# A change to a kernel

A Trainium2 kernel in raw Bass. Each change is traced through the code before it is run; then its result is given, and at the end why.

## The inputs

From the reference program:

~~~python
D_MODEL = 1024
BATCH = 1
SEQ = 512
DEPTH = 1
CHUNK = 64
MEM_LEN = 256
CONV_DIM = D_MODEL
CONV_WIDTH = 3
SB_HEADS = 16
SB_HEAD_DIM = 64
SB_DIM = SB_HEADS * SB_HEAD_DIM
SB_BLOCK = 128
X_HEADS = 4
X_HEAD_DIM = 256
X_DIM = X_HEADS * X_HEAD_DIM
N_BRANCH = 3
D_FF = 4 * D_MODEL
EPS = 1e-6
IN_SPLITS = [CONV_DIM, CONV_DIM, CONV_DIM, SB_DIM, SB_DIM, SB_DIM, X_DIM, N_BRANCH * D_MODEL]
IN_COLS = int(sum(IN_SPLITS))
DEPTH_2 = 2
HEAD_DIM = 64
H_A = D_MODEL // (2 * HEAD_DIM)
A_PREV_CHUNKS = 8
MAX_REL_DIST = 256
H_B = D_MODEL // (2 * HEAD_DIM)
H_B_KV = H_B // 4
B_WINDOW = 128
B_PREV_CHUNKS = B_WINDOW // CHUNK
ATTN_PROJ = 3 * H_A * HEAD_DIM + H_B * HEAD_DIM + 2 * H_B_KV * HEAD_DIM
D_INNER = 2 * D_MODEL
SSM_HEAD_DIM = 64
SSM_HEADS = D_INNER // SSM_HEAD_DIM
SSM_GROUPS = 4
SSM_STATE = 128
SSM_CONV = 4
SSD_CHUNK = 64
SSM_CONV_CH = D_INNER + 2 * SSM_GROUPS * SSM_STATE
SSM_PROJ = D_INNER + SSM_CONV_CH + SSM_HEADS
FFN_CONV = 3
def setup_inputs(seed=0):
    out = dict(first_inputs(seed))
    for name, value in second_inputs(seed + 1).items():
        if name != "x":
            out[name + "_2"] = value
    return out
def setup_inputs(seed=0):
    import zlib
    import numpy as np
    out = dict(_drawn_inputs(seed))
    spreads = {}
    factors = {'g_mem': 8.0,
     'q_norm_g': 8.0,
     'k_norm_g': 8.0,
     'g_mlp': 2.67,
     'relpos_table_2': 114.864,
     'q_norm_a_2': 26.733,
     'k_norm_a_2': 25.725,
     'q_norm_b_2': 25.92,
     'k_norm_b_2': 27.817,
     'sinks_2': 7.637,
     'ssm_conv_b_2': 20.656,
     'ffn_conv_b_2': 32.77,
     'norm_ffn_2': 8.0,
     'ssm_a_log_2': 25.368,
     'ssm_d_2': 26.99,
     'ssm_norm_2': 43.091,
     'ssm_dt_bias_2': 6.883}
    for name, (base, spread) in spreads.items():
        noise = np.random.default_rng([zlib.crc32(name.encode()), seed]).standard_normal(out[name].shape)
        drawn = base * np.exp(spread * noise) if base else spread * noise
        out[name] = __import__('jax').numpy.asarray(drawn.astype(out[name].dtype))
    for name, factor in factors.items():
        out[name] = (out[name] * factor).astype(out[name].dtype)
    return out
~~~

## The kernel

This version passes the check below. Parts that the changes do not touch are left out, as marked.

~~~python
from contextlib import ExitStack
import concourse.bass as bass
from concourse import mybir
F32 = mybir.dt.float32
F32R = mybir.dt.float32r
ALU = mybir.AluOpType
ACT = mybir.ActivationFunctionType
AX = mybir.AxisListType
P = 128
SEQ = 512
D = 1024
MEM = 256
KD = D // P
TB = SEQ // P
EPS = 1e-6
BIG = 1e30
SB_HEADS, SB_DIM = 16, 64
X_HEADS, X_DIM = 4, 256
FF1 = 4096
A_HEADS = B_HEADS = 8
B_KV = 2
HD = 64
SSM_G, SSM_N, SSM_HEADS, SSM_P = 4, 128, 32, 64
# ... lines 24 to 53 left out
    def did(self, ins, sem=None):
        s = sem or self.step
        ins.then_inc(s, 1)
        self.count[s.name] = self.count.get(s.name, 0) + 1
        self.open[s.name] = (s, self.count[s.name])
    def sync(self):
        for s, v in self.open.values():
            self.eng.wait_ge(s, v)
        self.open = {}
def two_block_kernel(nc, dram, out):
    ctx = ExitStack()
    with ctx:
        def sem(name):
            return ctx.enter_context(nc.semaphore(name))
# ... lines 68 to 106 left out
        small = place("small", [64])
# ... lines 108 to 111 left out
        ident_r = place("ident_r", [P], F32R)
        neg_later_r = place("neg_later_r", [P], F32R)
        neg_ones_r = place("neg_ones_r", [P], F32R)
        neg_future_r = place("neg_future_r", [P], F32R)
# ... lines 116 to 124 left out
        SBW = 1280
        sb_e = at("sb_e", b_off, [SBW])
        sb_sp = [at(f"sb_sp{i}", b_off + (1 + i) * 5120, [SBW]) for i in range(2)]
        sb_sp_lo = [at(f"sb_sp_lo{i}", b_off + (1 + i) * 5120, [SBW], F32R) for i in range(2)]
        sb_sp_hi = [at("sb_sp_hi0", b_off + 5 * 5120, [SBW], F32R), at("sb_sp_hi1", xw_off, [SBW], F32R)]
# ... lines 130 to 142 left out
        strip = at("strip", d_off + 16384, [A_HEADS, SEQ])
# ... lines 144 to 163 left out
        def col(name, i=0, n=1):
            return par[:, PAR[name] + i:PAR[name] + i + n]
        def const(name, n=P):
            return con[:, CON[name]:CON[name] + n]
        ident = const("ident")
        bank = [ctx.enter_context(nc.psum_tensor(f"bank{i}", [P, SEQ], F32)) for i in range(8)]
        units, tiles, stage = [], [], {}
        def add_tile(w, c0, k0, kt, width=P):
# ... lines 172 to 191 left out
        for part in (3, 4, 5):
# ... lines 193 to 205 left out
        for half in range(FF1 // P // MLP_HALF):
# ... lines 207 to 239 left out
        for i in range(KD):
            add_tile(dram["ssm_w_out_2"], i * P, 0, 2 * KD)
        ffn_plan(1)
        begin("end")
        NU = len(units)
        def last_unit(t):
# ... lines 246 to 252 stand in the diff
        strip_flipped, strip_turned = sem("strip_flipped"), sem("strip_turned")
        unit_loaded = [sem(f"unit_loaded{i}") for i in range(RAW)]
        hi_ready = sem("hi_ready")
        lo_ready = sem("lo_ready")
        unit_used = sem("unit_used")
        pe_step, dve_step, act_step = sem("pe_step"), sem("dve_step"), sem("act_step")
        op_hi_done = sem("op_hi_done")
        op_ready = sem("op_ready")
        src_ready = sem("src_ready")
        sq_in, sq_ready, sq_used, ss_added, ss_summed = sem("sq_in"), sem("sq_ready"), sem("sq_used"), sem("ss_added"), sem("ss_summed")
        r0_ready, rstd_ready = sem("r0_ready"), sem("rstd_ready")
        sig_in, sig_ready = sem("sig_in"), sem("sig_ready")
        vT_ready, v_turned, v_tok_ready = sem("vT_ready"), sem("v_turned"), sem("v_tok_ready")
        sb_scored, sb_abs_done, sb_exp_ready, sb_sp_ready = sem("sb_scored"), sem("sb_abs_done"), sem("sb_exp_ready"), sem("sb_sp_ready")
        sb_hi_ready, sb_lo_ready = sem("sb_hi_ready"), sem("sb_lo_ready")
        sb_summed, sb_a_ready, sb_pv_done, sb_o_read = sem("sb_summed"), sem("sb_a_ready"), sem("sb_pv_done"), sem("sb_o_read")
        xk_ready, xq_ready = sem("xk_ready"), sem("xq_ready")
# ... lines 270 to 272 left out
        at_scored, at_biased, at_max_ready, at_exp_ready, at_p_ready = sem("at_scored"), sem("at_biased"), sem("at_max_ready"), sem("at_exp_ready"), sem("at_p_ready")
# ... lines 274 to 282 left out
        SQUARES_BEFORE_ATTN = 4 * KD + 2 * KD
# ... lines 284 to 291 left out
        A_SCORES = ((3, 0, 4, 0, 0), (2, 0, 3, 1, 0), (0, 0, 1, 1, 384), (1, 0, 2, 2, 0))
        B_SCORES = ((1, 0, 2, 0, 0), (2, 1, 2, 0, 256), (3, 2, 2, 1, 0), (0, 0, 1, 1, 256))
# ... lines 294 to 296 left out
        SB_OFF = (0, 512, 1024, 896)
        SB_BANK = ((0, 0), (1, 0), (2, 0), (1, 384))
        block = ctx.enter_context(nc.Block())
        @block.sync
        def _(sp):
# ... lines 302 to 308 stand in the diff
                sp.dma_start(raw[u % RAW][:, 0:n, 0:width], rows).then_inc(unit_loaded[u % RAW], 16)
                if u == tiles[stage["sb_out"]][0] + 4:
                    sp.wait_ge(sb_a_ready, 3 * SB_HEADS)
                    sp.wait_ge(sb_pv_done, SB_HEADS)
                    sp.dma_start(memx[:, :, :], dram["memT"]).then_inc(mem_in, 16)
                if u == tiles[stage["up0"]][0] + 4:
                    E = dram["rel"]
                    sp.wait_ge(strip_zone_free, 1)
                    sp.dma_start(strip[:, :, :], bass.AP(E.tensor, 0, [[1, P], [STRIP_E, A_HEADS], [1, SEQ]])).then_inc(strip_in, 16)
            for k in range(KD):
                sp.wait_ge(out_ready, k + 1)
                sp.dma_start(out[:, k, :], x[:, k, :]).then_inc(stored, 16)
            sp.wait_ge(stored, 16 * KD)
        @block.tensor
        def _(pe):
            lane = Lane(pe, pe_step)
            seen = {"op": 0, "sum": 0, "added": 0, "sq": SQUARES_BEFORE_ATTN}
            def tile(t, op, gen, n=SEQ):
                u0, nu, kt, width = tiles[t]
                dst = bank[t % 4][0:width, 0:n]
                for j in range(nu):
                    u = u0 + j
                    pe.wait_ge(lo_ready, u + 1)
                    for k in range(units[u][1]):
# ... lines 333 to 338 left out
                        pe.matmul(dst, wh, op[0][:, kk, 0:n], start=(kk == 0), stop=False)
                        pe.matmul(dst, wh, op[1][:, kk, 0:n], start=False, stop=False)
                        mm = pe.matmul(dst, wl, op[0][:, kk, 0:n], start=False, stop=(kk == kt - 1))
                    mm.then_inc(unit_used, 1)
            def head_norm_sum(k):
# ... lines 344 to 350 stand in the diff
                seen["sum"] += 1
# ... lines 352 to 358 stand in the diff
                if free_n > 0:
                    pe.wait_ge(free, free_n)
                for i, s in enumerate(srcs):
                    mm = pe.transpose(dst[:, i * P:(i + 1) * P], s, ident)
                mm.then_inc(done, 1)
# ... lines 364 to 386 left out
            def sb_scores(h):
# ... lines 388 to 390 left out
                for kb in range(TB):
                    b, c = SB_BANK[kb]
                    mm = pe.matmul(bank[s + b][:, c:c + SEQ - kb * P], kT[r:r + HD, j, kb * P:(kb + 1) * P],
                                   qT[r:r + HD, j, kb * P:SEQ], start=(c == 0), stop=False, skip_group_check=True)
# ... lines 395 to 411 stand in the diff
                if h >= 2:
                    pe.wait_ge(sb_o_read, h - 1)
                dst = bank[3 + 4 * (h % 2)]
                for kb in range(TB):
                    n = SEQ - kb * P
                    mm = pe.matmul(dst[0:HD, kb * P:SEQ], v_tok[:, kb, h * HD:(h + 1) * HD], sb_a[h % 2][:, SB_OFF[kb]:SB_OFF[kb] + n],
                                   start=(kb == 0), stop=(kb == TB - 1))
# ... lines 419 to 425 stand in the diff
                    sb_scores(h + 1)
                sb_sums(h)
                if h >= 1:
                    sb_values(h - 1)
            sb_values(SB_HEADS - 1)
            pe.wait_ge(sb_o_read, SB_HEADS)
# ... lines 432 to 453 left out
            def x_scores(h):
                if h >= 1:
                    pe.wait_ge(x_exp_ready, TB * h)
                for qb in range(TB):
                    for d in range(2):
                        mm = pe.matmul(bank[qb // 2][:, (qb % 2) * MEM:(qb % 2 + 1) * MEM], xq[:, 2 * h + d, qb * P:(qb + 1) * P],
# ... lines 460 to 462 left out
            for h in range(X_HEADS):
# ... lines 464 to 473 left out
                for d in range(2):
# ... lines 475 to 477 left out
                    for kb in range(2):
                        mm = pe.matmul(bank[5 + d][:, :], xv_tok[:, kb, n * P:(n + 1) * P], x_pT[:, kb, :], start=(kb == 0), stop=(kb == 1))
# ... lines 480 to 487 left out
            for half in range(FF1 // P // MLP_HALF):
# ... lines 489 to 493 left out
                if half == 0:
                    pe.wait_ge(strip_in, 16)
                    for h in range(A_HEADS):
                        if h >= 2:
                            pe.wait_ge(strip_turned, h - 1)
                        pe.matmul(bank[5 + h % 2][:, :], const("flip"), strip[:, h, :], start=True, stop=True).then_inc(strip_flipped, 1)
# ... lines 500 to 512 left out
                    vi += 1
            turn_v(vi, TB)
            vi += 1
# ... lines 516 to 522 stand in the diff
                if h < A_HEADS:
                    q, k = qk2[r:r + HD, h // 2, :], qk2[r:r + HD, AW + h // 2, :]
                else:
                    q, k = qk2[r:r + HD, 2 * AW + (h - A_HEADS) // 2, :], kb2[r:r + HD, (h - A_HEADS) // (B_HEADS // B_KV), :]
                if h:
                    pe.wait_ge(at_biased, h)
                for qb, k0, nk, b, c in A_SCORES if h < A_HEADS else B_SCORES:
# ... lines 530 to 539 stand in the diff
                        mm = pe.transpose(bank[3 + tb][:, tc:tc + P], at_s[h % 2][:, o:o + P], ident)
                mm.then_inc(at_turned, 1)
            def at_values(h):
# ... lines 543 to 545 left out
                for kb, q0, nq, b, c in sorted(A_TURNED if h < A_HEADS else B_TURNED):
# ... lines 547 to 551 left out
                    mm = pe.matmul(bank[6 + h % 2][0:HD, q0 * P:(q0 + nq) * P], v, at_pT[h % 2][:, b * SEQ + c:b * SEQ + c + nq * P],
                                   start=(kb == 0), stop=(kb == TB - 1), skip_group_check=True)
                mm.then_inc(at_pv_done, 1)
# ... lines 555 to 576 left out
            for g in range(SSM_G):
# ... lines 578 to 588 left out
                for j in range(len(SSM_ORDER)):
# ... lines 590 to 601 left out
                    if j == 4:
# ... lines 603 to 605 left out
                        for c in range(TB):
                            mm = pe.matmul(bank[7][:, c * P:(c + 1) * P], bT[:, c * P:(c + 1) * P], cT[:, c * P:(c + 1) * P], start=True, stop=True)
# ... lines 608 to 612 left out
                def head_row(h):
# ... lines 614 to 617 left out
                    pe.matmul(bank[4 - n % 2][:, :], sel, dt_acsT[0:SSM_HEADS, :], start=True, stop=False, skip_group_check=True).then_inc(row_done, 1)
                def head_mask(h):
# ... lines 620 to 622 left out
                    pe.matmul(bank[4 - n % 2][:, :], ident_r[:, :], mask, start=False, stop=True, skip_group_check=True).then_inc(row_masked, 1)
                def head_out(h):
# ... lines 625 to 629 left out
                    for c in range(TB):
                        dst = bank[5 + n % 2][0:SSM_P, c * P:(c + 1) * P]
                        mm = pe.matmul(dst, x_tok[:, c, h * SSM_P:(h + 1) * SSM_P], ssm_S[n % 3][:, c * P:(c + 1) * P], start=True, stop=(c == 0))
# ... lines 633 to 639 stand in the diff
                pe.wait_ge(x_tok_ready, bank_x + 5)
                pe.wait_ge(cb_ready, g + 1)
                pe.wait_ge(xw_ready, (g + 1) * TPG)
# ... lines 643 to 656 left out
                tile(t + i, opY, "ssm")
            ffn(1, "x6", "ffn1")
        @block.scalar
        def _(act):
            lane = Lane(act, act_step)
            n_ = {"src": 0, "sq": 0, "used": 0, "norm": 0, "sig": 0, "v": 0, "sq_in": 0, "hi": 0}
            act.preload_act_table_set("natural_log_exp_and_others")
            def split(u):
                if u >= NU:
                    return
                _, kt, width = units[u]
                act.wait_ge(unit_loaded[u % RAW], 16 * (u // RAW + 1))
# ... lines 669 to 675 stand in the diff
            def high(dst, source, ready=None, ready_n=None):
                if ready is None:
                    n_["src"] += 1
                    act.wait_ge(src_ready, n_["src"])
                else:
                    act.wait_ge(ready, ready_n)
                act.activation(dst, source, ACT.Copy).then_inc(op_hi_done, 1)
            def square(source, m):
                if m == 0 and n_["norm"]:
                    act.wait_ge(rstd_ready, n_["norm"])
                if m >= 2:
                    act.wait_ge(sq_used, n_["used"] + m - 1)
                n = source.shape[-1]
                act.activation(sq[m % 2][:, 0:n], source, ACT.Square).then_inc(sq_ready, 1)
            def root(n, count, width):
# ... lines 691 to 696 stand in the diff
                lane.sync()
                act.activation(norm_r[:, 0:n], norm_ln[:, 0:n], ACT.Exp, scale=-0.5).then_inc(r0_ready, 1)
            def prepare(k, gain, source=None, dst=opA, first=False):
                if source is None:
                    if not first:
                        n_["src"] += 1
                        act.wait_ge(src_ready, n_["src"])
                    source = x[:, k, :]
                act.activation(dst[0][:, k, :], source, ACT.Copy, scale=gain).then_inc(op_hi_done, 1)
                square(source, k)
            def gate():
                n_["sig"] += 1
                act.wait_ge(sig_in, n_["sig"])
# ... lines 710 to 719 left out
            def v_out(dst, blocks):
                n = n_["v"]
                n_["v"] += 1
                act.wait_ge(v_turned, n + 1)
                act.activation(dst, bank[5 + n % 2][:, 0:blocks * P].rearrange("p (b c) -> p b c", c=P), ACT.Copy).then_inc(v_tok_ready, 1)
            act.wait_ge(params_in, 32)
            split(0)
# ... lines 727 to 734 stand in the diff
            for i in range(KD):
                for j in range(3):
                    ahead(t + 3 * i + j)
# ... lines 738 to 740 left out
            for i in range(3 * KD):
                ahead(t + i)
                if i > 2 * KD:
                    v_out(v_tok[:, :, (i - 1 - 2 * KD) * P:(i - 2 * KD) * P], TB)
            v_out(v_tok[:, :, (KD - 1) * P:KD * P], TB)
            SPANS = ((0, 0, 512), (1, 512, 512), (2, 1024, 256))
# ... lines 747 to 753 stand in the diff
                for b, c, w in SPANS:
                    lane.did(act.activation(sb_e[:, c:c + w], sb_e[:, c:c + w], ACT.Exp, scale=-1.0))
                lane.sync()
                for b, c, w in SPANS:
                    act.activation(sb_e[:, c:c + w], sb_e[:, c:c + w], ACT.Ln, bias=1.0).then_inc(sb_exp_ready, 1)
            def sb_weights(h):
# ... lines 760 to 762 left out
                for b, c, w in SPANS:
                    act.activation(sb_a[h % 2][:, c:c + w], bank[4 * (h % 2) + b][:, 0:w], ACT.Exp).then_inc(sb_a_ready, 1)
            def sb_high(h):
# ... lines 766 to 783 stand in the diff
            for k in range(KD):
                prepare(k, col("g_mem", k), memx[:, k, :], opM)
            root(MEM, KD, D)
            t = stage["mem_kv"]
            for i in range(2 * KD):
                ahead(t + i)
                if i < KD:
                    n_["sq_in"] += 1
                    act.wait_ge(sq_in, n_["sq_in"])
# ... lines 793 to 806 left out
            XS = float(X_DIM) ** -0.5
            def x_exp(h):
# ... lines 809 to 812 left out
                for qb in range(TB):
                    act.activation(x_p[h % 2][:, qb, :], bank[qb // 2][:, (qb % 2) * MEM:(qb % 2 + 1) * MEM], ACT.Exp,
                                   bias=small[:, o + TB + qb:o + TB + qb + 1], scale=XS,
                                   accum_out=small[:, o + 2 * TB + qb:o + 2 * TB + qb + 1]).then_inc(x_exp_ready, 1)
            x_exp(0)
            for h in range(X_HEADS):
                for kb in range(2):
                    act.wait_ge(x_turned, 2 * h + kb + 1)
                    if h:
                        act.wait_ge(x_pv_done, 2 * h)
                    act.activation(x_pT[:, kb, :], bank[2 + kb][:, :], ACT.Copy).then_inc(x_pT_ready, 1)
# ... lines 824 to 828 left out
            def residual(name, gain=None, width_g=None):
                t = stage[name]
                for i in range(KD):
                    ahead(t + i)
# ... lines 833 to 838 stand in the diff
                t = stage[f"up{half}"]
                for i in range(MLP_HALF):
                    ahead(t + i)
                    high(hid1[0][:, i, :], src[:, :])
                if half == 0:
                    for h in range(A_HEADS):
                        act.wait_ge(strip_flipped, h + 1)
                        act.activation(strip[:, h, :], bank[5 + h % 2][:, :], ACT.Copy).then_inc(strip_turned, 1)
                residual(f"down{half}", ("norm_mix_2", 0) if half else None)
            t = stage["attn_in"]
            for i in range(4 * AW + 2):
                ahead(t + i)
                if i <= 3 * AW:
                    n_["sq_in"] += 1
                    act.wait_ge(sq_in, n_["sq_in"])
                    if i >= 2:
                        act.wait_ge(ss_summed, n_["norm"])
                    act.activation(sq[i % 2][:, :], qk2[:, i, :] if i < 3 * AW else src[:, :], ACT.Square).then_inc(sq_ready, 1)
                if 1 <= i <= 3 * AW + 1:
                    root(SEQ, 1, HD)
# ... lines 859 to 861 left out
            v_out(vb_tok[:, :, :], TB)
            AH = A_HEADS + B_HEADS
# ... lines 864 to 877 stand in the diff
                    act.wait_ge(at_pv_done, h - 1)
                spans = A_SPANS if h < A_HEADS else B_SPANS
                for b, n in spans:
                    ins = act.activation(at_pT[h % 2][:, b * SEQ:b * SEQ + n], bank[3 + b][:, 0:n], ACT.Copy)
                    if b == len(spans) - 1:
                        ins.then_inc(at_pT_ready, 1)
                    else:
# ... lines 885 to 894 stand in the diff
                t = stage[f"ffn_in{layer}"]
                for i in range(KF2):
                    ahead(t + 2 * i)
                    gate()
                    ahead(t + 2 * i + 1)
                    high(hid2[0][:, i, :], src[:, :])
                act.preload_act_table_set("natural_log_exp_and_others")
                residual(f"ffn_out{layer}", after)
# ... lines 903 to 908 stand in the diff
            lane.sync()
            act.activation(dt_e[0:S32, :], dt_e[0:S32, :], ACT.Exp, scale=-1.0).then_inc(dt_exp, 1)
# ... lines 911 to 913 left out
            for c in range(TB):
                act.activation(dt_wT[0:S32, c * P:(c + 1) * P], dt_acsT[0:S32, c * P:(c + 1) * P], ACT.Exp,
                               bias=dt_acsT[0:S32, c * P + P - 1:c * P + P], scale=-1.0).then_inc(dt_w, 1)
            xt = [0]
            def x_out_tok(dst):
# ... lines 919 to 921 left out
                act.activation(dst, bank[5 + n % 2][:, :].rearrange("p (b c) -> p b c", c=P), ACT.Copy).then_inc(x_tok_ready, 1)
            for g in range(SSM_G):
                t = stage[f"ssm{g}"]
                for j, (kind, i) in enumerate(SSM_ORDER):
# ... lines 926 to 932 left out
                    if j == 2:
                        x_out_tok(b_tok[:, :, :])
                        if g == 0:
                            act.wait_ge(dt_turned, 1)
                            n = TB * S32
                            act.activation(dt_tok[:, 0, :, :].rearrange("p b c -> p (b c)"), bank[7][:, 0:n], ACT.Copy, scale=-1.0).then_inc(dt_tok_ready, 1)
                            act.activation(dt_tok[:, 1:3, :, :].rearrange("p a b c -> p (a b c)"), bank[7][:, n:3 * n], ACT.Copy).then_inc(dt_tok_ready, 1)
                            act.activation(e_last[:, :, :].rearrange("p b c -> p (b c)"), bank[7][:, 3 * n:], ACT.Exp).then_inc(dt_tok_ready, 1)
                    if j in (4, 6, 8):
# ... lines 942 to 947 stand in the diff
                    act.wait_ge(row_done, n + 1)
                    if n >= 3:
                        act.wait_ge(y_done, n - 2)
                    act.activation(ssm_E[n % 3][:, :], row[:, :], ACT.Exp).then_inc(e_ready, 1)
                    act.wait_ge(row_masked, n + 1)
                    for c in range(TB):
                        cc = slice(c * P, (c + 1) * P)
                        ins = act.activation(ssm_S[n % 3][:, cc], row[:, cc], ACT.Exp, bias=dt_tok[:, 0, c, n:n + 1])
                        if c == TB - 1:
                            ins.then_inc(s_ready, 1)
# ... lines 958 to 973 left out
        def _(dve):
            lane = Lane(dve, dve_step)
            did, sync = lane.did, lane.sync
            n_ = {"hi": 0, "sq": 0, "norm": 0, "sig": 0, "v": 0}
            V = nc.vector
            def split(u):
                if u >= NU:
                    return
                _, kt, width = units[u]
# ... lines 983 to 989 stand in the diff
                    split(u + 2)
            def arrive(t, n=SEQ):
                dve.wait_ge(unit_used, last_unit(t) + 1)
                return bank[t % 4][0:tiles[t][3], 0:n]
            def low(dst, source, gain=None):
                n_["hi"] += 1
                dve.wait_ge(op_hi_done, n_["hi"])
# ... lines 997 to 1003 left out
            def add_square(m, count, n=SEQ):
                n_["sq"] += 1
                dve.wait_ge(sq_ready, n_["sq"])
# ... lines 1007 to 1012 left out
            def norm(dst, n, width):
# ... lines 1014 to 1064 left out
            did(V.memset(pad[:, 0:3], 0.0))
            dve.wait_ge(params_in, 32)
            split(0)
# ... lines 1068 to 1075 stand in the diff
            t = stage["conv"]
            for i in range(KD):
                ahead(t + 3 * i)
                did(V.tensor_tensor(tmp2[:, :], arrive(t + 3 * i), R, ALU.mult))
                ahead(t + 3 * i + 1)
# ... lines 1081 to 1099 left out
            sync()
            SPANS = ((0, 0, 512), (1, 512, 512), (2, 1024, 256))
            def sb_softplus(h):
# ... lines 1103 to 1122 stand in the diff
                sync()
                did(V.tensor_copy(src[r:r + HD, :], bank[3 + 4 * (h % 2)][0:HD, :]), sb_o_read)
                if h % 2:
                    low(pair(opC, h // 2), src[:, :])
            sb_softplus(0)
            sb_low(0)
# ... lines 1129 to 1138 stand in the diff
            for k in range(KD):
                low(pair(opM, k), memx[:, k, :], col("g_mem", k))
                add_square(k, KD, MEM)
            RM = rstd_m[:, :]
            norm(RM, MEM, D)
            def head_norm(dst, k, n, r, name, ready=None):
# ... lines 1145 to 1172 left out
            def x_share(h):
# ... lines 1174 to 1177 left out
                for qb in range(TB):
                    ins = V.tensor_scalar(x_p[h % 2][:, qb, :], x_p[h % 2][:, qb, :], small[:, o + 3 * TB + qb:o + 3 * TB + qb + 1], None, ALU.mult)
# ... lines 1180 to 1198 left out
            def residual(name, prep=None, result=False):
                t = stage[name]
                def finish(k):
                    low(pair(opA, k), x[:, k, :], col(prep[0], prep[1] + k))
                    add_square(k, KD)
                for i in range(KD):
                    ahead(t + i)
                    did(V.tensor_tensor(x[:, i, :], x[:, i, :], arrive(t + i), ALU.add), *((src_ready,) if prep else (out_ready,) if result else ()))
                    if prep and i:
# ... lines 1208 to 1213 stand in the diff
                t = stage[f"up{half}"]
                for i in range(MLP_HALF):
                    ahead(t + i)
                    did(V.tensor_tensor(tmp[:, :], arrive(t + i), R, ALU.mult))
# ... lines 1218 to 1226 stand in the diff
                if i > 3 * AW:
                    v_in(t + i, R, SEQ)
                else:
                    did(V.tensor_tensor(qk2[:, i, :] if i < 3 * AW else src[:, :], arrive(t + i), R, ALU.mult), sq_in)
                    n_["sq"] += 1
# ... lines 1232 to 1242 left out
            AH = A_HEADS + B_HEADS
            def at_max(h):
                o = 32 * (h % 2)
                s_ = at_s[h % 2]
# ... lines 1247 to 1250 left out
                rows = A_SCORES if h < A_HEADS else B_SCORES
                for qb, _, nk, b, c in rows:
                    w = nk * P
                    part, ps = s_[:, b * SEQ + c:b * SEQ + c + w], bank[b][:, c:c + w]
                    if h < A_HEADS:
                        ins = V.tensor_tensor(part, ps, strip[:, h, SEQ - w:SEQ], ALU.add)
                    else:
                        dist = con[:, CON["dist_b"] + 2 * P - w:CON["dist_b"] + 2 * P]
                        ins = V.scalar_tensor_tensor(part, dist, 2.0 ** (-8.0 * (h - A_HEADS + 1) / B_HEADS), ps, ALU.mult, ALU.add)
# ... lines 1260 to 1269 left out
                    did(V.tensor_scalar(small[:, o + TB:o + 2 * TB], small[:, o:o + TB], col("sinks_2", h - A_HEADS), -1.0, ALU.max, ALU.mult), at_max_ready)
                else:
                    did(V.tensor_scalar(small[:, o + TB:o + 2 * TB], small[:, o:o + TB], -1.0, None, ALU.mult), at_max_ready)
            def at_out(h):
                r = HD * (h % 2)
                dve.wait_ge(at_pv_done, h + 1)
                sync()
                did(V.tensor_copy(src[r:r + HD, :], bank[6 + h % 2][0:HD, :]), at_o_read)
                if h % 2:
# ... lines 1279 to 1300 stand in the diff
            for h in range(AH):
                if h + 1 < AH:
                    at_share(h + 1)
                if h + 2 < AH:
# ... lines 1305 to 1325 left out
            ahead(t)
            e, v, u, lnu, dtT = dt_e[0:S32, :], dt_m[0:S32, :], dt_d[0:S32, :], dt_wT[0:S32, :], dt_dtT[0:S32, :]
# ... lines 1328 to 1333 stand in the diff
            sync()
            did(V.tensor_scalar(u, u, -1.0, None, ALU.add))
# ... lines 1336 to 1353 left out
                did(V.tensor_tensor_scan(dt_acsT[0:S32, cc], const("ones")[0:S32, :], u[:, cc], 0.0, ALU.mult, ALU.add), dt_acs)
# ... lines 1355 to 1365 left out
            for g in range(SSM_G):
                t = stage[f"ssm{g}"]
                for j, (kind, i) in enumerate(SSM_ORDER):
# ... lines 1369 to 1378 left out
                    dst = {"b": bT[:, :], "c": cT[:, :], "x": xs[:, i, :]}[kind]
# ... lines 1380 to 1383 left out
                    did(V.tensor_tensor(dst, tmp[:, :], sig[:, :], ALU.mult), xs_ready)
                    if j == 2 and g:
                        norm(z_rstd[:, :], SEQ, SSM_IN // SSM_G)
                    if j == 5:
                        dve.wait_ge(cb_done, g + 1)
# ... lines 1389 to 1394 stand in the diff
                    if c == 0:
                        did(V.tensor_copy(state[:, 0, :], bank[5][:, :]), state_ready)
                    else:
                        d = e_last[:, c, h0:h0 + HPG].rearrange("p (h o) -> p h o", o=1).to_broadcast([P, HPG, SSM_P])
                        s_ = state[:, c, :]
# ... lines 1400 to 1482 left out
    seen = (m // HD <= i // HD + 2) & (m // HD >= i // HD)
# ... lines 1484 to 1497 left out
    dram = {n: nc.dram_tensor(n, v.shape, F32, kind="ExternalInput").ap() for n, v in arrays.items()}
# ... lines 1499 to 1502 left out
~~~

## The check

Each version is built for the chip and then run in the instruction-level simulator with its race detector on. The run must end, and the outputs must be finite and agree with the reference within bounds. A version can fail by a data race, a semaphore race, a deadlock, NaN or inf, wrong values, a read of memory that it has not written, or a refusal by the build. The simulator fills memory that was never written with NaN and refuses most reads of bytes that still belong to an earlier tile.

## Change 1, to the kernel above

~~~diff
--- before.py
+++ after.py
@@ -246,7 +246,7 @@
             return tiles[t][0] + tiles[t][1] - 1
         params_in = sem("params_in")
         con_r_ready = sem("con_r_ready")
-        x_in = sem("x_in")
+        x_in = [sem(f"x_in{i}") for i in range(KD // 2)]
         mem_in = sem("mem_in")
         strip_in = sem("strip_in")
         strip_zone_free = sem("strip_zone_free")
@@ -302,7 +302,7 @@
             sp.dma_start(par[:, :], dram["par"]).then_inc(params_in, 16)
             sp.dma_start(con[:, :], dram["con"]).then_inc(params_in, 16)
             for k in range(0, KD, 2):
-                sp.dma_start(x[:, k:k + 2, :], dram["xT"][:, k:k + 2, :]).then_inc(x_in, 16)
+                sp.dma_start(x[:, k:k + 2, :], dram["xT"][:, k:k + 2, :]).then_inc(x_in[k // 2], 16)
             for u, (rows, n, width) in enumerate(units):
                 if u >= RAW:
                     sp.wait_ge(lo_ready, u - RAW + 1)
@@ -344,7 +344,7 @@
                 i = seen["sum"]
                 seen["sum"] += 1
                 pe.wait_ge(sq_ready, seen["sq"] + k + 1)
-                pe.wait_ge(rstd_ready, i)
+                pe.wait_ge(r0_ready, i)
                 pe.matmul(bank[4][:, :], const("head_ones"), sq[k % 2][:, :], start=True, stop=True).then_inc(ss_summed, 1)
             def norm_sum(n=SEQ, ones="ones"):
                 i = seen["sum"]
@@ -352,7 +352,7 @@
                 seen["added"] += 1
                 pe.wait_ge(ss_added, seen["added"])
                 if i:
-                    pe.wait_ge(rstd_ready, i)
+                    pe.wait_ge(r0_ready, i)
                 pe.matmul(bank[4][:, 0:n], const(ones), ss[:, 0:n], start=True, stop=True).then_inc(ss_summed, 1)
             def turn(srcs, dst, ready, ready_n, free, free_n, done):
                 pe.wait_ge(ready, ready_n)
@@ -395,17 +395,20 @@
                 mm.then_inc(sb_scored, 1)
             def sb_sums(h):
                 s = 4 * (h % 2)
-                pe.wait_ge(sb_lo_ready, h + 1)
-                for kb in range(TB):
-                    b, c = SB_BANK[kb]
-                    n = SEQ - kb * P
-                    dst = bank[s + b]
+                for span, blocks in enumerate(((0,), (1,), (2, 3))):
+                    pe.wait_ge(sb_lo_ready, 3 * h + span + 1)
+                    for kb in blocks:
+                        b, c = SB_BANK[kb]
+                        pe.matmul(bank[s + b][:, c:c + P], ident_r[:, :], neg_future_r[:, :], start=False, stop=False, skip_group_check=True)
                     for sp_ in (sb_sp_hi[h % 2], sb_sp_lo[h % 2]):
-                        pe.matmul(dst[:, c:c + n], neg_later_r[:, :], sp_[:, SB_OFF[kb]:SB_OFF[kb] + n], start=False, stop=False, skip_group_check=True)
-                        for later in range(kb + 1, TB):
-                            m = SEQ - later * P
-                            pe.matmul(dst[:, c + n - m:c + n], neg_ones_r[:, :], sp_[:, SB_OFF[later]:SB_OFF[later] + m], start=False, stop=False, skip_group_check=True)
-                    mm = pe.matmul(dst[:, c:c + P], ident_r[:, :], neg_future_r[:, :], start=False, stop=True, skip_group_check=True)
+                        for kb in blocks:
+                            n = SEQ - kb * P
+                            part = sp_[:, SB_OFF[kb]:SB_OFF[kb] + n]
+                            for to in range(kb + 1):
+                                b, c = SB_BANK[to]
+                                c += (kb - to) * P
+                                ones = neg_later_r if to == kb else neg_ones_r
+                                mm = pe.matmul(bank[s + b][:, c:c + n], ones[:, :], part, start=False, stop=(span == 2), skip_group_check=True)
                 mm.then_inc(sb_summed, 1)
             def sb_values(h):
                 pe.wait_ge(sb_a_ready, 3 * (h + 1))
@@ -419,7 +422,7 @@
                 mm.then_inc(sb_pv_done, 1)
             pe.wait_ge(v_tok_ready, vi)
             pe.wait_ge(vT_ready, vi)
-            pe.wait_ge(rstd_ready, seen["sum"])
+            pe.wait_ge(r0_ready, seen["sum"])
             sb_scores(0)
             for h in range(SB_HEADS):
                 if h + 1 < SB_HEADS:
@@ -516,7 +519,7 @@
             pe.wait_ge(at_q_ready, 3 * AW + 1)
             pe.wait_ge(v_tok_ready, vi)
             pe.wait_ge(vT_ready, vi)
-            pe.wait_ge(rstd_ready, seen["sum"])
+            pe.wait_ge(r0_ready, seen["sum"])
             AH = A_HEADS + B_HEADS
             def at_scores(h):
                 r = HD * (h % 2)
@@ -530,10 +533,10 @@
                     mm = pe.matmul(bank[b][:, c:c + nk * P], q[:, qb * P:(qb + 1) * P], k[:, k0 * P:(k0 + nk) * P], start=True, stop=True)
                 mm.then_inc(at_scored, 1)
             def at_turn(h):
-                pe.wait_ge(at_p_ready, h + 1)
                 if h:
                     pe.wait_ge(at_pT_ready, h)
-                for qb, k0, nk, b, c in A_SCORES if h < A_HEADS else B_SCORES:
+                for n, (qb, k0, nk, b, c) in enumerate(A_SCORES if h < A_HEADS else B_SCORES):
+                    pe.wait_ge(at_p_ready, TB * h + n + 1)
                     for i in range(nk):
                         tb, tc = next((tb, tc + (qb - q0) * P) for kb, q0, _, tb, tc in (A_TURNED if h < A_HEADS else B_TURNED) if kb == k0 + i)
                         o = b * SEQ + c + i * P
@@ -633,7 +636,7 @@
                         if c:
                             mm = pe.matmul(dst, state[:, c - 1, h * SSM_P:(h + 1) * SSM_P], ssm_E[n % 3][:, c * P:(c + 1) * P], start=False, stop=True)
                     mm.then_inc(y_done, 1)
-                pe.wait_ge(rstd_ready, seen["sum"])
+                pe.wait_ge(r0_ready, seen["sum"])
                 head_row(0)
                 pe.wait_ge(z_taken, TPG * (g + 1))
                 head_row(1)
@@ -669,7 +672,13 @@
                 if u >= SPLIT:
                     act.wait_ge(unit_used, u - SPLIT + 1)
                 act.activation(w_hi[u % SPLIT][:, 0:kt, 0:width], raw[u % RAW][:, 0:kt, 0:width], ACT.Copy).then_inc(hi_ready, 1)
+            hurried = set()
+            def hurry(t):
+                ahead(t)
+                hurried.add(t)
             def ahead(t):
+                if t in hurried:
+                    return
                 u0, nu, _, _ = tiles[t]
                 for u in range(u0, u0 + nu):
                     split(u + 2)
@@ -691,6 +700,8 @@
                 n_["norm"] += 1
                 n_["used"] += count - 1
                 act.wait_ge(ss_summed, n_["norm"])
+                if n_["norm"] > 1:
+                    act.wait_ge(rstd_ready, n_["norm"] - 1)
                 eps = con[:, CON["eps"]:CON["eps"] + 1]
                 lane.did(act.activation(norm_ln[:, 0:n], bank[4][:, 0:n], ACT.Ln, bias=eps, scale=1.0 / width))
                 lane.did(act.activation(norm_m[:, 0:n], bank[4][:, 0:n], ACT.Identity, bias=eps, scale=1.0 / width))
@@ -727,8 +738,8 @@
             split(1)
             for dst, name in ((ident_r, "ident"), (neg_later_r, "neg_later"), (neg_ones_r, "neg_ones"), (neg_future_r, "neg_future"), (neg_before_r, "neg_before")):
                 act.activation(dst[:, :], const(name), ACT.Copy).then_inc(con_r_ready, 1)
-            act.wait_ge(x_in, 16 * (KD // 2))
             for k in range(KD):
+                act.wait_ge(x_in[k // 2], 16)
                 prepare(k, col("g_mix", k), first=True)
             root(SEQ, KD, D)
             t = stage["conv"]
@@ -747,7 +758,7 @@
             def sb_soft(h):
                 act.wait_ge(sb_scored, h + 1)
                 if h:
-                    act.wait_ge(sb_sp_ready, h)
+                    act.wait_ge(sb_sp_ready, 3 * h)
                 for b, c, w in SPANS:
                     lane.did(act.activation(sb_e[:, c:c + w], bank[4 * (h % 2) + b][:, 0:w], ACT.Abs), sb_abs_done)
                 lane.sync()
@@ -766,18 +777,19 @@
                 if h % 2:
                     high(opC[0][:, h // 2, :], src[:, :], sb_o_read, h + 1)
             def sb_sp_high(h):
-                act.wait_ge(sb_sp_ready, h + 1)
-                act.activation(sb_sp_hi[h % 2][:, :], sb_sp[h % 2][:, :], ACT.Copy).then_inc(sb_hi_ready, 1)
+                for i, (b, c, w) in enumerate(SPANS):
+                    act.wait_ge(sb_sp_ready, 3 * h + i + 1)
+                    act.activation(sb_sp_hi[h % 2][:, c:c + w], sb_sp[h % 2][:, c:c + w], ACT.Copy).then_inc(sb_hi_ready, 1)
             sb_soft(0)
             sb_sp_high(0)
             for h in range(SB_HEADS):
                 if h + 1 < SB_HEADS:
                     sb_soft(h + 1)
                 sb_weights(h)
+                if h + 1 < SB_HEADS:
+                    sb_sp_high(h + 1)
                 if h >= 1:
                     sb_high(h - 1)
-                if h + 1 < SB_HEADS:
-                    sb_sp_high(h + 1)
             sb_high(SB_HEADS - 1)
             gated("sb_out")
             act.wait_ge(mem_in, 16)
@@ -833,6 +845,7 @@
                     if gain is not None:
                         prepare(i, col(*gain[0:1], gain[1] + i))
                 if gain is not None:
+                    hurry(t + KD)
                     root(SEQ, KD, D)
             residual("w_out", ("g_mlp", 0))
             for half in range(FF1 // P // MLP_HALF):
@@ -864,14 +877,13 @@
             def at_exp(h):
                 act.wait_ge(at_max_ready, h + 1)
                 o = 32 * (h % 2)
+                if h >= A_HEADS:
+                    act.activation(small[:, o + 3 * TB:o + 4 * TB], small[:, o + TB:o + 2 * TB], ACT.Exp, bias=col("sinks_2", h - A_HEADS)).then_inc(at_exp_ready, 1)
                 for qb, _, nk, b, c in A_SCORES if h < A_HEADS else B_SCORES:
                     s_ = at_s[h % 2][:, b * SEQ + c:b * SEQ + c + nk * P]
                     act.activation(s_, s_, ACT.Exp, bias=small[:, o + TB + qb:o + TB + qb + 1],
                                    accum_out=small[:, o + 2 * TB + qb:o + 2 * TB + qb + 1]).then_inc(at_exp_ready, 1)
-                if h >= A_HEADS:
-                    act.activation(small[:, o + 3 * TB:o + 4 * TB], small[:, o + TB:o + 2 * TB], ACT.Exp, bias=col("sinks_2", h - A_HEADS)).then_inc(at_exp_ready, 1)
             at_exp(0)
-            at_exp(1)
             for h in range(AH):
                 act.wait_ge(at_turned, h + 1)
                 if h >= 2:
@@ -885,10 +897,10 @@
                         lane.did(ins)
                         if b == len(spans) - 2:
                             lane.sync()
+                if h + 1 < AH:
+                    at_exp(h + 1)
                 if h and h % 2 == 0:
                     high(opB[0][:, (h - 1) // 2, :], src[:, :], at_o_read, h)
-                if h + 2 < AH:
-                    at_exp(h + 2)
             high(opB[0][:, KD - 1, :], src[:, :], at_o_read, AH)
             residual("attn_out", ("norm_ffn_2", 0))
             def ffn(layer, after):
@@ -903,6 +915,7 @@
             ffn(0, ("norm_mix_2", KD))
             S32 = SSM_HEADS
             ahead(stage["dt"])
+            hurry(stage["ssm0"])
             act.wait_ge(dt_in, 1)
             lane.did(act.activation(dt_e[0:S32, :], dt_m[0:S32, :], ACT.Abs))
             lane.did(act.activation(small[0:S32, 0:1], col("a_log")[0:S32, :], ACT.Exp))
@@ -942,6 +955,8 @@
                         x_out_tok(x_tok[:, :, (j // 2 - 2) * P:(j // 2 - 1) * P])
                 act.preload_act_table_set("natural_log_exp_and_others")
                 x_out_tok(x_tok[:, :, (TPG - 1) * P:TPG * P])
+                if g + 1 < SSM_G:
+                    hurry(stage[f"ssm{g + 1}"])
                 def decay(h):
                     n = g * HPG + h
                     row = bank[4 - n % 2]
@@ -983,7 +998,13 @@
                 dve.wait_ge(hi_ready, u + 1)
                 did(V.tensor_tensor(w_lo[u % SPLIT][:, 0:kt, 0:width], raw[u % RAW][:, 0:kt, 0:width],
                                     w_hi[u % SPLIT][:, 0:kt, 0:width].bitcast(F32), ALU.subtract), lo_ready)
+            hurried = set()
+            def hurry(t):
+                ahead(t)
+                hurried.add(t)
             def ahead(t):
+                if t in hurried:
+                    return
                 sync()
                 u0, nu, _, _ = tiles[t]
                 for u in range(u0, u0 + nu):
@@ -1068,8 +1089,8 @@
             split(1)
             did(V.tensor_scalar(col("q_norm_a_2"), col("q_norm_a_2"), HD ** -0.5, None, ALU.mult))
             did(V.tensor_scalar(col("q_norm_b_2"), col("q_norm_b_2"), HD ** -0.5, None, ALU.mult))
-            dve.wait_ge(x_in, 16 * (KD // 2))
             for k in range(KD):
+                dve.wait_ge(x_in[k // 2], 16)
                 low(pair(opA, k), x[:, k, :], col("g_mix", k))
                 add_square(k, KD)
             norm(R, SEQ, D)
@@ -1103,20 +1124,22 @@
                 s_ = sb_sp[h % 2]
                 if h >= 2:
                     dve.wait_ge(sb_summed, h - 1)
+                past = const("past")
                 for i, (b, c, w) in enumerate(SPANS):
                     dve.wait_ge(sb_exp_ready, 3 * h + i + 1)
                     did(V.scalar_tensor_tensor(s_[:, c:c + w], bank[4 * (h % 2) + b][:, 0:w], 0.0, sb_e[:, c:c + w], ALU.max, ALU.add))
-                sync()
-                past = const("past").rearrange("p (o k) -> p o k", o=1).to_broadcast([P, 2, P])
-                first = s_[:, 0:1024].rearrange("p (b k) -> p b k", k=512)[:, :, 0:P]
-                rest = s_[:, 896:1152].rearrange("p (b k) -> p b k", k=P)
-                did(V.tensor_tensor(first, first, past, ALU.mult))
-                sync()
-                did(V.tensor_tensor(rest, rest, past, ALU.mult), sb_sp_ready)
+                    sync()
+                    if i == 1:
+                        own = s_[:, c:c + w].rearrange("p (b k) -> p b k", k=P)[:, 0:TB:TB - 1, :]
+                        did(V.tensor_tensor(own, own, past.rearrange("p (o k) -> p o k", o=1).to_broadcast([P, 2, P]), ALU.mult), sb_sp_ready)
+                    else:
+                        did(V.tensor_tensor(s_[:, c:c + P], s_[:, c:c + P], past, ALU.mult), sb_sp_ready)
             def sb_low(h):
-                dve.wait_ge(sb_hi_ready, h + 1)
-                sync()
-                did(V.tensor_tensor(sb_sp_lo[h % 2][:, :], sb_sp[h % 2][:, :], sb_sp_hi[h % 2][:, :].bitcast(F32), ALU.subtract), sb_lo_ready)
+                for i, (b, c, w) in enumerate(SPANS):
+                    dve.wait_ge(sb_hi_ready, 3 * h + i + 1)
+                    if i == 0:
+                        sync()
+                    did(V.tensor_tensor(sb_sp_lo[h % 2][:, c:c + w], sb_sp[h % 2][:, c:c + w], sb_sp_hi[h % 2][:, c:c + w].bitcast(F32), ALU.subtract), sb_lo_ready)
             def sb_out(h):
                 r = HD * (h % 2)
                 dve.wait_ge(sb_pv_done, h + 1)
@@ -1129,10 +1152,9 @@
             for h in range(SB_HEADS):
                 if h + 1 < SB_HEADS:
                     sb_softplus(h + 1)
+                    sb_low(h + 1)
                 if h >= 1:
                     sb_out(h - 1)
-                if h + 1 < SB_HEADS:
-                    sb_low(h + 1)
             sb_out(SB_HEADS - 1)
             gated("sb_out")
             dve.wait_ge(mem_in, 16)
@@ -1208,6 +1230,7 @@
                         finish(i - 1)
                 if prep:
                     finish(KD - 1)
+                    hurry(t + KD)
                     norm(R, SEQ, D)
             residual("w_out", ("g_mlp", 0))
             for half in range(FF1 // P // MLP_HALF):
@@ -1218,9 +1241,10 @@
                     sync()
                     did(V.scalar_tensor_tensor(src[:, :], tmp[:, :], 0.0, tmp[:, :], ALU.max, ALU.mult), src_ready)
                     low(pair(hid1, i), src[:, :])
+                if half:
+                    dve.wait_ge(strip_turned, A_HEADS)
+                    did(V.memset(strip[0:HD, :, SEQ - HD:SEQ], -BIG))
                 residual(f"down{half}", ("norm_mix_2", 0) if half else None)
-            dve.wait_ge(strip_turned, A_HEADS)
-            did(V.memset(strip[0:HD, :, SEQ - HD:SEQ], -BIG))
             t = stage["attn_in"]
             for i in range(4 * AW + 2):
                 ahead(t + i)
@@ -1279,22 +1303,17 @@
                     low(pair(opB, h // 2), src[:, :])
             def at_share(h):
                 o = 32 * (h % 2)
-                dve.wait_ge(at_exp_ready, TB * (h + 1) + max(0, h + 1 - A_HEADS))
-                total, share = small[:, o + 2 * TB:o + 3 * TB], small[:, o:o + TB]
-                if h >= A_HEADS:
-                    did(V.tensor_tensor(total, total, small[:, o + 3 * TB:o + 4 * TB], ALU.add))
+                before = TB * h + max(0, h - A_HEADS) + (h >= A_HEADS)
+                for i, (qb, _, nk, b, c) in enumerate(A_SCORES if h < A_HEADS else B_SCORES):
+                    total, share = small[:, o + 2 * TB + qb:o + 2 * TB + qb + 1], small[:, o + qb:o + qb + 1]
+                    dve.wait_ge(at_exp_ready, before + i + 1)
+                    if h >= A_HEADS:
+                        did(V.tensor_tensor(total, total, small[:, o + 3 * TB + qb:o + 3 * TB + qb + 1], ALU.add))
+                        sync()
+                    did(V.reciprocal(share, total))
                     sync()
-                did(V.reciprocal(share, total))
-                sync()
-                rows = A_SCORES if h < A_HEADS else B_SCORES
-                for qb, _, nk, b, c in rows:
                     s_ = at_s[h % 2][:, b * SEQ + c:b * SEQ + c + nk * P]
-                    ins = V.tensor_scalar(s_, s_, small[:, o + qb:o + qb + 1], None, ALU.mult)
-                    if qb == rows[-1][0]:
-                        sync()
-                        did(ins, at_p_ready)
-                    else:
-                        did(ins)
+                    did(V.tensor_scalar(s_, s_, share, None, ALU.mult), at_p_ready)
             at_max(0)
             at_max(1)
             at_share(0)
@@ -1328,6 +1347,7 @@
             did(V.tensor_tensor(v, arrive(t), rstd[0:S32, :], ALU.mult))
             sync()
             did(V.tensor_scalar(v, v, col("dt_bias")[0:S32, :], None, ALU.add), dt_in)
+            hurry(stage["ssm0"])
             dve.wait_ge(dt_exp, 1)
             did(V.tensor_scalar(u, e, 1.0, None, ALU.add), dt_ln_in)
             dve.wait_ge(dt_ln, 1)
@@ -1389,6 +1409,8 @@
                         did(V.tensor_tensor(cbm[:, :, :], bank[7][:, :].rearrange("p (c l) -> p c l", l=P),
                                             const("causal").rearrange("p (o l) -> p o l", o=1).to_broadcast([P, TB, P]), ALU.mult), cb_ready)
                 sync()
+                if g + 1 < SSM_G:
+                    hurry(stage[f"ssm{g + 1}"])
                 h0 = g * HPG
                 for c in range(TB - 1):
                     dve.wait_ge(upd_done, g * (TB - 1) + c + 1)
~~~

### Trace

1. Inventory of the diff.
- `x_in` becomes four semaphores, one per DMA of two k-slices of `x`.
- PE guards on bank 4 and the later phases move from `rstd_ready` to `r0_ready`; `root` gains a wait on `rstd_ready`.
- `sb_sums` runs in three spans; `sb_sp_ready`, `sb_hi_ready` and `sb_lo_ready` count 3 per head. `sb_sp_high` and `sb_low` move ahead of `sb_high` and `sb_out`.
- `at_turn`, `at_share`: `at_p_ready` counts 4 per head. `at_exp` issues the sink first, one head ahead instead of two.
- `hurry` runs `ahead` of a next tile early; the later `ahead` returns at once, on ACT and DVE.
- The `strip` memset moves before `residual("down1")`.

2. `x_in`. DMA k//2 increments its own semaphore by 16, and both readers wait `x_in[k // 2], 16` before slice k. For k=0, 3, 7 the indices are 0, 1, 3. Each semaphore has one DMA, so 16 means that pair landed, which is what the Trainium skill's DMA page asks of an in-flight transfer. Three extra semaphores are a small growth.

3. `r0_ready` for bank 4. Is ACT finished with bank 4 when r0 fires? `norm_ln` and `norm_m` both read it under `lane.did`, then `lane.sync()` runs before the Exp that increments `r0_ready`. Both ACT reads are complete. The body of DVE's `norm` is left out; the names show it fed from `norm_r` and `norm_m`.
The SBUF copies need the old guard: ACT must not overwrite `norm_m`, `norm_r` while norm n-1 reads them. `act.wait_ge(rstd_ready, n_["norm"] - 1)` stands before the first write. It adds no cycle: PE formerly waited for the same count before the sum that feeds this root.

4. Does any PE consumer need rstd itself? Before `sb_scores(0)` the `vT_ready` and `v_tok_ready` waits remain; before attention `at_q_ready, 3 * AW + 1` counts the normalised q and k; before `head_row(0)` the need is bank 4 (row bank 4 - 0). No printed matmul reads the norm result itself.

5. `sb_sums` algebra. Blocks sit at 0, 512, 1024, 896 with widths 512, 384, 256, 128. Span 0 holds block 0, span 1 (512..1024) holds blocks 1 and 3, span 2 holds block 2. PE takes block 3 in its last span, after count 3h+3, so its data is present. Block 3 to target 1: c = 0 + 256, n = 128, columns 256..384; the old form for kb=1, later=3 wrote the same columns. Block 2 to 0: 256..512. Block 3 to 3: bank s+1, 384..512. The same set of products is summed in another order.
Flags: all use `start=False`, so no bits are cleared after `sb_scores`; `stop` has no effect on the bits by the skill's PSUM page. The last matmul increments `sb_summed`.

6. Could PE write bank s while DVE or ACT still reads the scores? `sb_low(h)` runs `sync()` at i == 0, which waits for all three softplus reads of PSUM, and only then increments `sb_lo_ready`. ACT's Abs reads precede `sb_exp_ready`, on which softplus waited. No overlap remains.

7. Masks. `s_[:, 512:1024]` as four blocks, `0:4:3`, picks blocks 0 and 3, that is 512..640 and 896..1024; the other spans mask 0..128 and 1024..1152. These are the four old blocks. `sync()` stands between each write and its mask. ACT's `sb_soft(h)` waits `3 * h`; the last mask follows a sync over the last read of `sb_e`, so reuse is safe. `sb_sp_hi[h % 2]` is rewritten only after `sb_sp_ready`, behind `sb_summed, h - 1`, which covers PE's reads for h-2.

8. Order of the softbreak loops, h=1. ACT: soft(2), weights(1), sp_high(2), high(0). DVE: softplus(2), low(2), out(0). weights(1) needs sums(1), which needs low(1) from the trip before. low(2) needs sp_high(2), after weights(1). out(0) needs values(0), issued by PE after sums(1). For odd heads `low` in `sb_out` needs ACT's `sb_high`, after sp_high. The chain runs forward; at h=15 the new calls are skipped on both.

9. Attention counts. Head 0: exp ready 1..4, `before` = 0. Head 8: 32 earlier, sink 33, rows 34..37; `before` = 32 + 0 + 1 = 33. Head 9: sink 38, `before` = 36 + 1 + 1 = 38. Head 15: 32 + 35 = 67 earlier, sink 68; `before` = 60 + 7 + 1 = 68. `at_turn` waits 4h+n+1, and each of the four rows increments once. In `at_share` the add, reciprocal and scale are separated by `sync()`, which a pointer scalar needs.

10. Attention order. exp(h+1) now follows copy(h), which needs turn(h), which needs share(h), finished in the previous DVE trip. `high` in ACT's trip h+1 follows exp(h+2), which needs the maximum of head h+2; the printed condition `if h + 2 < AH` follows `at_share(h + 1)`. The exact remaining calls and PE's loop are left out; nothing printed closes a cycle. Banks 3 to 5 are protected by `at_pT_ready, h`, now waited first.

11. `strip`. `strip_turned` reaches 8 in half 0, and the memset waits 8 in half 1, after ACT's last copy. `at_max` reads it much later, behind syncs.

12. `hurry` order. w_out's t + KD is taken by both engines; the splits are the same sequence moved earlier, before `root` and `norm`. ss sums and operands are finished before the call, so PE can reach the next tile. SPLIT and the unit sizes are left out, so whether a hurried unit could need its own tile first cannot be counted.
Banks: DVE's hurry runs `sync()` first, so reads of all tiles up to t-1 are complete before the new `lo_ready`.

13. The skipped sync. `return` stands above `sync()` in DVE's `ahead`. In up0 the first product reads `R` right after `norm(R, SEQ, D)`, and `arrive` waits only on PE, which no longer follows rstd. The skill's VectorE page says program order does not make such a read safe. Does `norm` end with a sync? That tail is left out; the same question holds for attn_in, ffn_in0 and perhaps dt. The printed lines neither close nor prove it.

14. Weighing. Counts, banks, masks and the new order of the softbreak loops close on printed lines. The riskiest access is the first read of `R` after a hurried tile; it is safe only if `norm` waits for its own last write, and a missing wait there would be a data race. The deepest changed access that does close is PE's early write to bank s, by the `sync()` in `sb_low`. The forecast is a pass, with that race as the main alternative and a slot deadlock in `hurry` behind it.

Verdict before the run: it passes the check (chance of passing: 63 in 100).

### Result

The version passed the check.

## Why change 1 passed

A near version failed with a data race:

~~~text
PsumBankConflict: PSUM bank conflict (core 0): Activation READ(bank0) and the earlier PE WRITE(bank0) both use PSUM bank 0, partitions 0-31, and nothing orders them: the earlier instruction is PE instruction #1578 and engine Activation is only synchronized with PE instructions through #1573.
Prior Instruction I-2668 :  PE Matmult out=[dt.float32@bank0_set:[[512, 128], [1, 128]]] in=[dt.float32r@neg_future_r_84_set:[[128, 128], [1, 128]], dt.float32r@ident_r_81_set:[[128, 128], [1, 128]]] start_tensor_calc=False stop_tensor_calc=False tile_size=(128, 128) tile_position=(0, 0) 
[cut]
~~~

From that version to this one:

~~~diff
--- before.py
+++ after.py
@@ -396,9 +396,9 @@
             def sb_sums(h):
                 s = 4 * (h % 2)
-                for kb in range(TB):
-                    b, c = SB_BANK[kb]
-                    pe.matmul(bank[s + b][:, c:c + P], ident_r[:, :], neg_future_r[:, :], start=False, stop=False, skip_group_check=True)
-                for span, blocks in enumerate(((0,), (1, 3), (2,))):
+                for span, blocks in enumerate(((0,), (1,), (2, 3))):
                     pe.wait_ge(sb_lo_ready, 3 * h + span + 1)
+                    for kb in blocks:
+                        b, c = SB_BANK[kb]
+                        pe.matmul(bank[s + b][:, c:c + P], ident_r[:, :], neg_future_r[:, :], start=False, stop=False, skip_group_check=True)
                     for sp_ in (sb_sp_hi[h % 2], sb_sp_lo[h % 2]):
                         for kb in blocks:
~~~

The most exposed place is `sb_sums`, where PE adds into the banks that still hold head h's scores. ACT reads them with `ACT.Abs`, DVE with the `ALU.max` step. In this version `pe.wait_ge(sb_lo_ready, 3 * h + span + 1)` comes before every matmul of a span, the `neg_future_r` ones included.

The first count is enough for all three banks. `sb_low(h)` is issued after the whole of `sb_softplus(h)`, which waits for each `sb_exp_ready` and runs `sync()` after each PSUM read. ACT increments `sb_exp_ready` only after the Abs reads and `lane.sync()`.

The near version issued the four `neg_future_r` matmuls before any such wait. The message names that write: bank0, operands `neg_future_r` and `ident_r`, PE #1578, with Activation synchronized only through #1573. The gap fits the four matmuls of `sb_scores(1)` between head 0's last score and the first mask matmul. The read is likely head 0's Abs, ordered only by `sb_scored`; the message does not name it.

The rule is on the Trainium skill's PSUM page: two engines must not access one bank and quadrant at once, even at different columns. The message applies the same rule. The original kernel also waited on `sb_lo_ready` first and added the mask last.

The trace in hindsight. Step 6 decided it: it asked whether PE could write bank s while the scores are read, and found the `sb_lo_ready` chain.

One detail there is false: `sync()` in `sb_low` "which waits for all three softplus reads of PSUM". Those reads were already waited for by the `sync()` inside the loop of `sb_softplus`; at `sb_low` only the last mask is open. Step 14 repeats it with "by the `sync()` in `sb_low`". The ordering holds.

Steps 10, 12 and 13 rest on left-out lines: the attention loops, SPLIT and unit sizes, and the tail of `norm`. The pass shows no deadlock from `hurry` and no reported race on `R`, so the passing version has neither under the simulator; the chip was not run.

To carry over. When accumulating matmuls into a PSUM bank that ACT or DVE still reads are moved or split, check that a wait covering those reads comes before the first of them, including matmuls with constant operands that need no data wait.
